# A change to a kernel

A Trainium2 kernel in raw Bass for eight cores. Each change is traced through the code before it is run; then its result is given, and at the end why.

## The inputs

From the reference program:

~~~python
D_MODEL = 1024
BATCH = 8
SEQ = 2048
DEPTH = 1
HEAD_DIM = 64
ATTN_HEADS = 8
DILATION_GROUPS = ((128, 1), (512, 4), (2048, 16))
N_GROUPS = len(DILATION_GROUPS)
ATTN_WIDTH = ATTN_HEADS * HEAD_DIM
QKV_WIDTH = N_GROUPS * ATTN_WIDTH
BLOCK = 128
ROPE_THETA = 10000.0
NEG_INF = -1e30
SSM_GROUP = 16
SSM_GROUPS = 32
SSM_WIDTH = SSM_GROUP * SSM_GROUPS
SSM_STATE = 64
DT_MIN = 1e-3
DT_MAX = 1e-1
N_BRANCH = 2
IN_WIDTH = 3 * QKV_WIDTH + SSM_WIDTH + N_BRANCH * D_MODEL
D_FF = -(-(8 * D_MODEL) // (3 * 256)) * 256
DN_ALPHA = (2.0 * DEPTH) ** 0.25
DN_BETA = (8.0 * DEPTH) ** -0.25
LN_EPS = 1e-5
def setup_inputs(seed: int = 0) -> dict:
    key = jax.random.key(seed)
    ks = jax.random.split(key, 24)
    f32 = jnp.float32
    L = DEPTH
    def nrm(k, shape, scale):
        return jax.random.normal(k, shape, f32) * scale
    x = jax.random.normal(ks[0], (BATCH, SEQ, D_MODEL), f32)
    w_in = nrm(ks[1], (L, D_MODEL, IN_WIDTH), D_MODEL ** -0.5)
    b_gate = nrm(ks[2], (L, N_BRANCH, D_MODEL), 0.02)
    w_attn_br = nrm(ks[3], (L, ATTN_WIDTH, D_MODEL), ATTN_WIDTH ** -0.5)
    w_ssm_br = nrm(ks[4], (L, SSM_WIDTH, D_MODEL), SSM_WIDTH ** -0.5)
    w_out = nrm(ks[5], (L, D_MODEL, D_MODEL), DN_BETA * D_MODEL ** -0.5)
    ssm_a_re = -0.5 + nrm(ks[6], (L, SSM_GROUPS, SSM_STATE), 0.01)
    ssm_a_im = (math.pi * jnp.arange(SSM_STATE, dtype=f32))[None, None, :] + nrm(ks[7], (L, SSM_GROUPS, SSM_STATE), 0.01)
    ssm_log_dt = jax.random.uniform(ks[8], (L, SSM_GROUPS), f32, math.log(DT_MIN), math.log(DT_MAX))
    ssm_b_re = nrm(ks[9], (L, SSM_GROUPS, SSM_STATE, SSM_GROUP), (2 * SSM_GROUP) ** -0.5)
    ssm_b_im = nrm(ks[10], (L, SSM_GROUPS, SSM_STATE, SSM_GROUP), (2 * SSM_GROUP) ** -0.5)
    ssm_c_re = nrm(ks[11], (L, SSM_GROUPS, SSM_GROUP, SSM_STATE), SSM_STATE ** -0.5)
    ssm_c_im = nrm(ks[12], (L, SSM_GROUPS, SSM_GROUP, SSM_STATE), SSM_STATE ** -0.5)
    ssm_d = nrm(ks[13], (L, SSM_WIDTH), 1.0)
    w_glu = nrm(ks[14], (L, SSM_WIDTH, 2 * SSM_WIDTH), SSM_WIDTH ** -0.5)
    ln1_g = 1.0 + nrm(ks[15], (L, D_MODEL), 0.02)
    ln1_b = nrm(ks[16], (L, D_MODEL), 0.02)
    w_ff_gate = nrm(ks[17], (L, D_MODEL, D_FF), D_MODEL ** -0.5)
    w_ff_up = nrm(ks[18], (L, D_MODEL, D_FF), D_MODEL ** -0.5)
    w_ff_down = nrm(ks[19], (L, D_FF, D_MODEL), DN_BETA * D_FF ** -0.5)
    ln2_g = 1.0 + nrm(ks[20], (L, D_MODEL), 0.02)
    ln2_b = nrm(ks[21], (L, D_MODEL), 0.02)
    return {"x": x, "w_in": w_in, "b_gate": b_gate, "w_attn_br": w_attn_br,
            "w_ssm_br": w_ssm_br, "w_out": w_out, "ssm_a_re": ssm_a_re,
            "ssm_a_im": ssm_a_im, "ssm_log_dt": ssm_log_dt, "ssm_b_re": ssm_b_re,
            "ssm_b_im": ssm_b_im, "ssm_c_re": ssm_c_re, "ssm_c_im": ssm_c_im,
            "ssm_d": ssm_d, "w_glu": w_glu, "ln1_g": ln1_g, "ln1_b": ln1_b,
            "w_ff_gate": w_ff_gate, "w_ff_up": w_ff_up, "w_ff_down": w_ff_down,
            "ln2_g": ln2_g, "ln2_b": ln2_b}
~~~

## The kernel

This version passes the check below. Parts that the changes do not touch are left out, as marked.

~~~python
import math
from contextlib import ExitStack
import numpy as np
import concourse.bass as bass
import concourse.mybir as mybir
from concourse.bass_utils import run_bass_kernel_spmd
F32 = mybir.dt.float32
BF16 = mybir.dt.bfloat16
I32 = mybir.dt.int32
AF = mybir.ActivationFunctionType
ALU = mybir.AluOpType
S_LEN = 2048
D = 1024
# ... lines 14 to 23 left out
def _consts():
    c = {}
    c["ident"] = np.eye(128, dtype=np.float32)
    half = 32
# ... lines 28 to 38 left out
def build_program():
    nc = bass.Bass("TRN2", target_bir_lowering=False)
    def din(name, shape, dt=F32):
        return nc.dram_tensor(name, list(shape), dt, kind="ExternalInput").ap()
# ... lines 43 to 59 left out
    w_fd_d = din("w_ff_down", [128, 22, D])
    out_d = nc.dram_tensor("out", [S_LEN, D], F32, kind="ExternalOutput").ap()
    hscr = nc.dram_tensor("hscr", [S_LEN, D], F32, kind="Internal").ap()
    mscr = nc.dram_tensor("mscr", [4, 128, 5, 2048], BF16, kind="Internal").ap()
    escr = nc.dram_tensor("escr", [4, 128, 2, 1024], F32, kind="Internal").ap()
    gtb = nc.dram_tensor("gtb", [8, 128, NKT, 2, 128], BF16, kind="Internal").ap()
    ffb = nc.dram_tensor("ffb", [11, 128, NKT, 2, 256], BF16, kind="Internal").ap()
    brb = nc.dram_tensor("brb", [128, 20, 1024], BF16, kind="Internal").ap()
    fdb = nc.dram_tensor("fdb", [128, 22, D], BF16, kind="Internal").ap()
    kscr = nc.dram_tensor("kscr", [32, 16, KROW], BF16, kind="Internal").ap()
    def at(name, word, shape, dt):
        return nc.alloc_sbuf_tensor_at(name, list(shape), dt, offset=SBUF0 + 4 * word)
    class Arena:
        def __init__(self, word):
            self.word = word
        def take(self, name, shape, dt):
            n = 1
            for v in shape[1:]:
                n *= v
            t = at(name, self.word, shape, dt)
            self.word += n // 2 if dt == BF16 else n
            assert SBUF0 + 4 * self.word <= 229368, name
            return t
    fixed = Arena(0)
    xT = fixed.take("xT", [128, NKT, S_LEN], BF16)
    ident = fixed.take("ident", [128, 128], BF16)
# ... lines 86 to 89 left out
    A0 = fixed.word
# ... lines 91 to 94 left out
    YgT = at("YgT", A0 + 4096, [128, 4, 4, 512], BF16)
    ar = Arena(A0 + 4096)
# ... lines 97 to 109 left out
    ECB = [at("ECB%d" % i, A0 + 2048 * i, [128, 2, 1024], F32) for i in range(2)]
# ... lines 111 to 114 left out
    W1B = [at("W1B%d" % i, A0 + 12288 + 1024 * i, [128, 2048], BF16) for i in range(2)]
    WDB = [at("WDB%d" % i, A0 + 14336 + 1024 * i, [128, 2048], BF16) for i in range(2)]
    GX = at("GX", A0 + 16384, [128, 2048], F32)
    GX2 = at("GX2", A0 + 29696, [128, 2048], F32)
    PEX, PTU, PKI = (at(nm, A0 + 16384 + 544 * i, [128, 32, 17], F32) for i, nm in enumerate(("PEX", "PTU", "PKI")))
# ... lines 120 to 125 left out
    ULB = [at("ULB%d" % i, A0 + 2048 + 512 * i, [128, 1024], BF16) for i in range(4)]
    KSB = at("KSB", A0 + 31744, [128, 4, 2, KROW], BF16)
    ar = Arena(A0 + 41984)
    X2 = ar.take("X2", [128, 32, 16], F32)
# ... lines 130 to 169 stand in the diff
    PSALL = es.enter_context(nc.psum_tensor("ps", [128, 8, 512], F32))
    PS = [PSALL[:, i, :] for i in range(8)]
    def sem(name):
        return es.enter_context(nc.semaphore(name))
    def sems(name, n):
        return [sem("%s%d" % (name, i)) for i in range(n)]
    d_ident, d_ssmc, d_rope = sem("d_ident"), sem("d_ssmc"), sem("d_rope")
    d_xin = sems("d_xin", 8)
    d_wqkv = sems("d_wqkv", 2)
    d_wu, d_wv0 = sem("d_wu"), sem("d_wv0")
# ... lines 180 to 186 stand in the diff
    d_ln1, d_ln2, d_wdn, d_wf = sem("d_ln1"), sem("d_ln2"), sem("d_wdn"), sems("d_wf", NWS)
    d_xj, d_hs, d_out, d_hj = sems("d_xj", 2), sems("d_hs", 4), sems("d_out", 2), sems("d_hj", 2)
    p_xt, a_xev = sem("p_xt"), sem("a_xev")
    g_vones = sem("g_vones")
    p_proj, v_rmul, v_q, g_q = sem("p_proj"), sem("v_rmul"), sem("v_q"), sem("g_q")
    p_v, a_vev = sem("p_v"), sem("a_vev")
    p_qk, a_exp, g_sel, p_pv, v_acc = sem("p_qk"), sem("a_exp"), sem("g_sel"), sem("p_pv"), sem("v_acc")
    a_nln, a_nexp, v_norm = sem("a_nln"), sem("a_nexp"), sem("v_norm")
    v_gen, a_gen = sem("v_gen"), sem("a_gen")
    p_u, a_uev, p_ul, a_ul = sem("p_u"), sem("a_uev"), sem("p_ul"), sem("a_ul")
# ... lines 197 to 203 stand in the diff
    p_wo, v_res, v_st, a_sq, v_nb, a_ln, v_lg, g_lb = (sem("p_wo"), sem("v_res"), sem("v_st"), sem("a_sq"),
                                                       sem("v_nb"), sem("a_ln"), sem("v_lg"), sem("g_lb"))
    a_hb, p_ht, v_ht = sem("a_hb"), sem("p_ht"), sem("v_ht")
    p_ff, a_sg, v_at, p_dn = sem("p_ff"), sem("a_sg"), sem("v_at"), sem("p_dn")
# ... lines 208 to 214 left out
    for it in range(6):
        for blk in range(16):
            count += len(key_blocks(it, blk))
# ... lines 218 to 223 stand in the diff
    def chunks(t, n):
        return t.rearrange("p (k c) -> p k c", k=n)
    V = {}
    def dve_program(e):
# ... lines 228 to 234 left out
        for it in range(6):
            for bi in range(16):
# ... lines 237 to 243 left out
                if it == 3:
                    for m in NORM_MUL.get(bi, ()):
                        norm_mul(e, 0, m)
                if it == 0 and bi == 0:
# ... lines 248 to 255 stand in the diff
        c, half = divmod(u, 2)
        n = it * 8 + c
        qk, tc = divmod(c, 4)
        ps = PS[2 * (c % 2) + half if it == 0 else 6 + half]
        csl = slice(tc * 512, (tc + 1) * 512)
        cs, sn = cosT[:, csl], sinT[:, csl]
        e.wait_ge(p_proj, 2 * n + half + 1)
        if half == 0:
            if n:
                e.wait_ge(v_q, n)
            e.tensor_tensor(out=RA[:], in0=ps, in1=cs, op=ALU.mult).then_inc(v_rmul, 1)
            if n >= 2:
                e.wait_ge(g_q, n - 1)
# ... lines 269 to 295 left out
        if (it, bi) in PHASE_STEPS:
# ... lines 297 to 303 left out
    def norm_mul(e, hq, m):
        if hq == 0 and m == 0:
            for i in range(2):
                e.wait_ge(d_es[i], 32)
        tc, pr = divmod(m, 2)
        csl = slice(tc * 512, (tc + 1) * 512)
        e.wait_ge(a_nexp, 8 * hq + m + 1)
        for i in range(2):
            e.tensor_tensor(out=attnT[64 * i:64 * i + 64, tc, 2 * hq + pr, :], in0=ACC[0:64, 2 * pr + i, csl],
                            in1=ZT[0:64, i, :], op=ALU.mult).then_inc(v_norm, 1)
    k = [0]
    def mark(ins):
        k[0] += 1
        return ins.then_inc(v_gen, 1)
# ... lines 318 to 320 left out
    def tt(e, out, in0, in1, op):
        own(e)
        mark(e.tensor_tensor(out=out, in0=in0, in1=in1, op=op))
    def ts(e, out, in0, s1, op0):
        own(e)
        mark(e.tensor_scalar(out=out, in0=in0, scalar1=s1, scalar2=None, op0=op0))
    def cp(e, out, in_):
        own(e)
        mark(e.tensor_copy(out=out, in_=in_))
    def magnitude(e, out, in_):
        own(e)
        mark(e.scalar_tensor_tensor(out=out, in0=in_, scalar=-1.0, in1=in_, op0=ALU.mult, op1=ALU.max))
# ... lines 333 to 345 left out
    def dve_prepare(e):
# ... lines 347 to 371 left out
        mark(e.reciprocal(out=sc(iDEN), in_=sc(iDEN)))
# ... lines 373 to 410 left out
        for q in range(4):
# ... lines 412 to 423 left out
            V["xr", q] = k[0]
# ... lines 425 to 427 left out
    def phases(e, q, step):
        ec = ECB[q % 2]
        if step == 0:
            if q >= 2:
                e.wait_ge(d_es[q % 2], 16)
            tt(e, ec[:, 1, :].rearrange("p (g c) -> p g c", g=8),
               CIDX.rearrange("p (o c) -> p o c", o=1).to_broadcast([128, 8, 128]),
               over_cols(TH16[:, 8 * q:8 * q + 8], 128), ALU.mult)
        elif step == 1:
            cp(e, ec[:, 0, :].bitcast(I32), ec[:, 1, :])
        elif step == 2:
            cp(e, ec[:, 0, :], ec[:, 0, :].bitcast(I32))
        else:
# ... lines 441 to 491 stand in the diff
            j = 4 * c + i
            for nh in range(2):
                hsl = slice(nh * 512, (nh + 1) * 512)
# ... lines 495 to 500 left out
                e.scalar_tensor_tensor(out=HT1[i][:, hsl], in0=XJ[j % 2][:, hsl], scalar=ALPHA, in1=PS[6 + nh],
# ... lines 502 to 505 left out
            for nh in range(2):
                e.bn_stats(out=STC[:, i, 6 * nh:6 * nh + 6], in_=HT1[i][:, nh * 512:(nh + 1) * 512]).then_inc(v_st, 1)
# ... lines 508 to 609 left out
    def pe_program(e):
# ... lines 611 to 616 left out
        for it in range(6):
            for bi in range(16):
# ... lines 619 to 622 left out
                    projection(e, it + 1, todo[1:])
                else:
# ... lines 625 to 632 stand in the diff
        for u in us:
            if u < 16:
# ... lines 635 to 637 left out
    def qk_proj(e, it, u):
        c, half = divmod(u, 2)
# ... lines 640 to 643 left out
        if it == 0:
            bank = 2 * (c % 2) + half
            if c >= 2:
                e.wait_ge(v_rmul, 4 * (n - 2) + 2 + 2 * half)
        else:
            bank = 6 + half
# ... lines 650 to 703 left out
    def pe_prepare(e):
        def transpose_x(j):
# ... lines 706 to 708 left out
            pst = PS[6 + j % 2].bitcast(BF16)
# ... lines 710 to 712 left out
        def input_map(q):
            e.wait_ge(v_gen, V["ls", q])
            for hb in range(2):
                if q:
                    e.wait_ge(a_w1, 2 * (q - 1) + hb + 1)
                pst = PS[2 + hb].bitcast(BF16)
                for i in range(8):
                    g8, mh = divmod(8 * hb + i, 2)
# ... lines 721 to 733 left out
        def chunk_inputs(q):
            e.wait_ge(a_uev, 16)
            for hb in range(2):
                n = 2 * q + hb
                e.wait_ge(*((a_xev, 16) if n < 2 else (a_ul, n - 1)))
                pst = PS[6 + hb].bitcast(BF16)
                for i in range(8):
                    g8, mh = divmod(8 * hb + i, 2)
# ... lines 742 to 769 left out
        for q in range(3):
            chunk_inputs(q)
# ... lines 772 to 836 stand in the diff
                    if f >= 2:
                        e.wait_ge(v_ys if which == 0 else a_glu, n - 1)
                    elif tc:
                        e.wait_ge(v_ma if which == 0 else v_ms, tc * 8 - 1 + f)
                    col = (f + 4 * which) * 128
                    for kt in range(4):
                        ins = e.matmul(PS[2 * (f % 2) + which], lhsT=Wglu[:, kt, col:col + 128], rhs=YgT[:, tc, kt, :],
                                       start=(kt == 0), stop=(kt == 3))
                    ins.then_inc(p_glu, 1)
            for dt in range(8):
                n = tc * 8 + dt
                if n < 8:
                    e.wait_ge(d_wgf[n % NWG], 16 * (n // NWG + 1))
                else:
                    e.wait_ge(d_wg[n % NWG], 16 * (n // NWG - (1 if n % NWG < 2 else 0)))
                for br in range(2):
# ... lines 853 to 856 left out
                    for kt in range(NKT):
                        ins = e.matmul(PS[4 + br], lhsT=WG[n % NWG][:, kt, br, :], rhs=xT[:, kt, csl],
                                       start=(kt == 0), stop=(kt == NKT - 1))
                    ins.then_inc(p_gate, 1)
                if dt < 2:
                    e.wait_ge(v_ys, tc * 4 + 3 + dt)
                else:
                    e.wait_ge(v_ma, n - 1)
                if n == 0:
                    e.wait_ge(d_wbr, 48)
                for kt in range(4):
                    ins = e.matmul(PS[2 * (n % 2)], lhsT=Wab[:, kt, dt * 128:(dt + 1) * 128], rhs=attnT[:, tc, kt, :],
                                   start=(kt == 0), stop=(kt == 3))
                ins.then_inc(p_ba, 1)
                e.wait_ge(*((v_ys, tc * 4 + 4) if dt < 2 else (v_ms, n - 1)))
                for kt in range(4):
                    ins = e.matmul(PS[1 + 2 * (n % 2)], lhsT=Wsb[:, kt, dt * 128:(dt + 1) * 128],
# ... lines 874 to 884 left out
    def mix_proj(e, c):
        if c == 0:
            e.wait_ge(d_wo, 16)
# ... lines 888 to 897 left out
    def h_transpose(e, c):
        for j in range(4 * c, 4 * c + 4):
# ... lines 900 to 904 left out
            pst = PS[4 + j % 2].bitcast(BF16)
# ... lines 906 to 944 left out
    def act_program(e):
        act_prepare(e)
        for it in range(6):
            for bi in range(16):
# ... lines 949 to 951 left out
                        if u >= 16:
                            values_out(e, it + 1, u - 16)
# ... lines 954 to 959 stand in the diff
                    e.wait_ge(v_gen, V["turn", q])
# ... lines 961 to 969 stand in the diff
        n = 16 * it + bi
        nk = len(key_blocks(it, bi))
        e.wait_ge(p_qk, n + 1)
        if n >= 2:
            e.wait_ge(p_pv, n - 1)
        e.activation(out=PB[bi % 2][:, :, 0:nk, :],
                     in_=PSALL[:, 0:4, 0:nk * 128].rearrange("p h (k q) -> p h k q", k=nk),
                     func=AF.Exp, scale=0.125).then_inc(a_exp, 1)
    def norm_exp(e, hq, m):
        tc, pr = divmod(m, 2)
        n = 8 * hq + m
        e.wait_ge(v_acc, 48 * (hq + 1))
        if n:
            e.wait_ge(a_nexp, n)
        e.activation(out=ZT[64:128, :, :], in_=ACC[64:128, 2 * pr:2 * pr + 2, tc * 512:(tc + 1) * 512],
                     func=AF.Ln).then_inc(a_nln, 1)
        e.wait_ge(a_nln, n + 1)
        if n:
            e.wait_ge(v_norm, 2 * n)
        e.activation(out=ZT[0:64, :, :], in_=ZT[64:128, :, :], func=AF.Exp, scale=-1.0).then_inc(a_nexp, 1)
# ... lines 990 to 994 left out
    def act_prepare(e):
# ... lines 996 to 1047 left out
        for s_ in range(16):
# ... lines 1049 to 1052 left out
            e.activation(out=U_sb[:, :, 15 - s_, :], in_=PS[s_ % 2].rearrange("p (g h) -> p g h", g=32),
                         func=AF.Copy).then_inc(a_uev, 1)
        for q in range(3):
            chunk_out(q)
# ... lines 1057 to 1074 stand in the diff
    def ln_norm(e, c, i):
        e.wait_ge(v_nb, 2 * c + 2)
        e.activation(out=HT1[i][:], in_=HT1[i][:], func=AF.Identity, scale=STC[:, i, 15:16],
                     bias=STC[:, i, 16:17]).then_inc(a_ln, 1)
    def ln_cast(e, c, i):
# ... lines 1080 to 1082 left out
        e.activation(out=HB[i][:], in_=HT1[i][:], func=AF.Copy).then_inc(a_hb, 1)
    def act_mix(e):
        for tc in range(4):
            for f in range(4):
# ... lines 1087 to 1090 left out
                elif tc:
# ... lines 1092 to 1133 left out
    def pool_program(e):
# ... lines 1135 to 1139 left out
        def load_qkv(it):
# ... lines 1141 to 1143 left out
            if it >= 2:
                e.wait_ge(p_v, 8 * (it - 1))
# ... lines 1146 to 1149 left out
        def copies(it):
            if it == 0:
                e.wait_ge(d_ks, 16 * 16)
                for lo, src in ((0, w_glu_d), (4, w_ab_d), (8, w_sb_d)):
                    e.dma_start(out=brb[:, lo:lo + 4, :], in_=src).then_inc(d_cb, 16)
            if it == 1:
# ... lines 1156 to 1164 stand in the diff
        for j in range(4, 8):
            load_x(j)
# ... lines 1167 to 1180 left out
        for it in range(6):
            for bi in range(16):
                mask(e, it, bi)
                if it < 5:
                    for u in units(bi):
                        if u < 16 and u % 2:
                            rope_add(e, it + 1, u // 2)
# ... lines 1188 to 1194 stand in the diff
        n = it * 8 + c
        qk, tc = divmod(c, 4)
        e.wait_ge(v_rmul, 4 * n + 4)
        e.tensor_tensor(out=(Qg if qk == 0 else Kg)[it % 2][:, 1, tc * 512:(tc + 1) * 512], in0=RC[n % 2][:],
                        in1=RD[n % 2][:], op=ALU.add).then_inc(g_q, 1)
    def mask(e, it, bi):
        e.wait_ge(a_exp, 16 * it + bi + 1)
        for ki, kb in enumerate(key_blocks(it, bi)):
# ... lines 1203 to 1206 left out
    def load_x_rows(e, j):
        if j >= 2:
            e.wait_ge(v_res, 2 * (j - 1))
        e.dma_start(out=XJ[j % 2][:], in_=x_tiles[j]).then_inc(d_xj[j % 2], 16)
    def ln_shift(e, c, i):
        j = 4 * c + i
        e.wait_ge(v_lg, j + 1)
        e.tensor_tensor(out=HT1[i][:], in0=HT1[i][:], in1=LN1[:, 1, :], op=ALU.add).then_inc(g_lb, 1)
# ... lines 1215 to 1225 stand in the diff
            e.dma_start(out=WG[n % NWG][:], in_=w_gate_d[n]).then_inc(d_wgf[n % NWG], 16)
        for n in range(6):
            load_wg(n)
        for tc in range(4):
            for dt in range(8):
                n = tc * 8 + dt
                e.wait_ge(v_ms, n + 1)
                if tc >= 2 and dt == 0:
                    e.wait_ge(p_wo, 8 * (tc - 1))
                e.tensor_tensor(out=MX[tc % 2][:, dt, :], in0=TM[n % 2][0][:], in1=TM[n % 2][1][:],
                                op=ALU.add).then_inc(g_mx, 1)
# ... lines 1237 to 1252 left out
    def pool_ffn(e):
        for j in range(16):
            e.wait_ge(v_lg, 17 + j)
            e.tensor_tensor(out=PRE[j % 2][:], in0=PRE[j % 2][:], in1=LN2[:, 1, :], op=ALU.add).then_inc(g_lb, 1)
            e.wait_ge(g_lb, 17 + j)
            e.dma_start(out=o_tiles[j], in_=PRE[j % 2][:]).then_inc(d_out[j % 2], 16)
    def sp_program(e):
# ... lines 1260 to 1264 left out
        e.wait_ge(v_gen, V["ls", 1])
        e.dma_start(out=cosT[:], in_=cos_d).then_inc(d_rope, 16)
# ... lines 1267 to 1280 stand in the diff
        store_chunk(1)
        store_chunk(2)
        store_maps(3)
        store_chunk(3)
        for q in range(4):
            e.wait_ge(v_gen, V["tap", q])
# ... lines 1287 to 1290 left out
        for q in range(4):
            wi = mscr[q, :, 3:5, :].rearrange("p a (g m c) -> p (a g) m c", g=4, m=2)
            for mh in range(2):
                for s_ in range(8):
                    o = (8 * mh + s_) * 16
                    e.dma_start(out=wi[16 * s_:16 * s_ + 16, :, mh, :],
                                in_=kscr[8 * q:8 * q + 8, :, o:o + 256].rearrange("g h c -> h g c")).then_inc(d_kx, 16)
        for q in range(4):
            e.wait_ge(a_ec, 2 * q + 2)
            e.dma_start(out=escr[q], in_=ECB[q % 2][:]).then_inc(d_es[q % 2], 16)
        for i in range(2):
            e.wait_ge(d_w1s[i], 32)
            e.wait_ge(d_wds[i], 32)
            e.wait_ge(d_es[i], 32)
# ... lines 1305 to 1326 stand in the diff
            e.wait_ge(d_wgf[n % NWG], 16 * (n // NWG + 1))
            e.dma_start(out=gtb[n], in_=WG[n % NWG][:]).then_inc(d_gs[n % NWG], 16)
        def load_wg(n):
            e.wait_ge(p_gate, 2 * (n - NWG) + 2)
            if n < 16:
                e.wait_ge(d_gs[(n - 8) % NWG], 16 * ((n - 8) // NWG + 1))
                if n < 14:
                    e.wait_ge(d_gs[n % NWG], 16 * ((n - NWG) // NWG + 1))
            e.dma_start(out=WG[n % NWG][:], in_=gtb[n % 8]).then_inc(d_wg[n % NWG], 16)
# ... lines 1336 to 1339 left out
        def load_h_rows(j):
            e.wait_ge(v_res, 32 + 2 * (j - 1) if j >= 2 else 32)
            e.wait_ge(d_hs[j % 4], 16 * (j // 4 + 1))
            e.dma_start(out=XJ[j % 2][:], in_=hscr[j * 128:(j + 1) * 128, :]).then_inc(d_hj[j % 2], 16)
# ... lines 1344 to 1349 stand in the diff
        store_wg(6)
        store_wg(7)
        for n in range(8, 32):
            load_wg(n)
            if n == 24:
                e.wait_ge(d_cf, 176)
                e.wait_ge(p_ba, 16)
                load_wf(0)
                load_wf(1)
        e.wait_ge(p_glu, 32)
        load_wf(2)
        load_wf(3)
        e.wait_ge(p_ba, 32)
        load_wf(4)
        load_wf(5)
        e.wait_ge(p_gate, 64)
        load_wf(6)
        e.wait_ge(d_cd, 32)
        e.wait_ge(p_bs, 32)
        e.wait_ge(v_ms, 32)
        e.wait_ge(g_mx, 32)
        e.dma_start(out=Wdn[:, 0:14, :], in_=fdb[:, 0:14, :]).then_inc(d_wdn, 16)
        loaded = 7
        for qt in range(4):
# ... lines 1374 to 1376 left out
            for kk in range(qt * 11, qt * 11 + 11):
# ... lines 1378 to 1380 left out
                if kk == 4:
                    e.wait_ge(p_wo, 32)
                    e.dma_start(out=Wdn[:, 14:22, :], in_=fdb[:, 14:22, :]).then_inc(d_wdn, 16)
# ... lines 1384 to 1440 left out
    for it in range(6):
# ... lines 1442 to 1468 left out
~~~

## The check

Each version is built for the chip and then run in the instruction-level simulator with its race detector on. The run must end, and the outputs must be finite and agree with the reference within bounds. A version can fail by a data race, a semaphore race, a deadlock, NaN or inf, wrong values, a read of memory that it has not written, or a refusal by the build. The simulator fills memory that was never written with NaN and refuses most reads of bytes that still belong to an earlier tile.

## Change 1, to the kernel above

~~~diff
--- before.py
+++ after.py
@@ -130,40 +130,41 @@
     Y1 = ar.take("Y1", [128, 32, 16], F32)
     Y2 = ar.take("Y2", [128, 32, 16], F32)
     PR = ar.take("PR", [128, 32, 17], F32)
-    MQ = [at("MQ%d" % i, A0 + o, [128, 5, 2048], BF16) for i, o in enumerate((16384, 23552))]
-    WI = [MQ[i][:, 3:5, :].rearrange("p a (g m c) -> p (a g) m c", g=4, m=2) for i in range(2)]
-    EQ = [at("EQ%d" % i, A0 + o, [128, 2, 1024], F32) for i, o in enumerate((21504, 33792))]
-    Ytok = at("Ytok", A0 + 28672, [128, 16, 128], BF16)
-    ar = Arena(A0 + 29696)
-    BM1 = ar.take("BM1", [128, 1024], F32)
-    BM2 = ar.take("BM2", [128, 1024], F32)
-    BSW = ar.take("BSW", [128, 1024], F32)
-    BGS = ar.take("BGS", [128, 1024], F32)
-    HP = at("HP", A0 + 35840, [128, 8, 128], BF16)
+    EQ = [at("EQ%d" % i, A0 + o, [128, 2, 1024], F32) for i, o in enumerate((19456, 33792))]
+    SCA = [at("SCA%d" % i, A0 + o, [128, 2, 2048], BF16) for i, o in enumerate((21504, 35840))]
+    SCB = [at("SCB%d" % i, A0 + o, [128, 3, 2048], BF16) for i, o in enumerate((23552, 26624))]
+    WI = [SCB[i][:, 1:3, :].rearrange("p a (g m c) -> p (a g) m c", g=4, m=2) for i in range(2)]
+    ar = Arena(A0 + 16384)
+    BM1 = ar.take("BM1", [128, 512], F32)
+    BM2 = ar.take("BM2", [128, 512], F32)
+    BGS = ar.take("BGS", [128, 512], F32)
+    HP = ar.take("HP", [128, 8, 128], BF16)
+    Ytok = ar.take("Ytok", [128, 16, 128], BF16)
     YS = [at("YS%d" % i, A0 + 16384 + 1024 * i, [128, 4, 512], BF16) for i in range(2)]
-    Wglu = at("Wglu", A0 + 12288, [128, 4, 1024], BF16)
-    Wab = at("Wab", A0 + 14336, [128, 4, 1024], BF16)
-    Wsb = at("Wsb", A0 + 36352, [128, 4, 1024], BF16)
+    Wglu = at("Wglu", A0 + 29696, [128, 4, 1024], BF16)
+    Wab = at("Wab", A0 + 31744, [128, 4, 1024], BF16)
+    Wsb = at("Wsb", A0 + 38400, [128, 4, 1024], BF16)
     Wo = at("Wo", A0 + 40448, [128, 8, 1024], BF16)
     MX = [at("MX%d" % i, A0 + o, [128, 8, 512], BF16) for i, o in enumerate((18432, 22016))]
     WG = [at("WG%d" % i, A0 + o, [128, NKT, 2, 128], BF16)
-          for i, o in enumerate((9216, 10240, 11264, 38400, 39424, 20480))]
+          for i, o in enumerate((20480, 9216, 10240, 11264, 36352, 37376))]
     NWG = 6
     GT = [[at("GT%d%d" % (i, b), A0 + 35328 + 512 * i + 256 * b, [128, 512], BF16) for b in range(2)] for i in range(2)]
-    TM = [[at("TM%d%d" % (i, b), A0 + 33280 + 1024 * i + 512 * b, [128, 512], F32) for b in range(2)] for i in range(2)]
+    TM = [[at("TM%d%d" % (i, b), A0 + (33792 + 1024 * i + 512 * b - 512 if i + b else 29184), [128, 512], F32)
+           for b in range(2)] for i in range(2)]
     LN1 = at("LN1", A0 + 24064, [128, 2, D], F32)
-    HT1 = [at("HT1%d" % i, A0 + 26112 + 1024 * i, [128, D], F32) for i in range(4)]
-    XJ = [at("XJ%d" % i, A0 + 30208 + 1024 * i, [128, D], F32) for i in range(2)]
-    HB = [at("HB%d" % i, A0 + o, [128, D], BF16) for i, o in enumerate((32256, 32768, 8192, 8704))]
+    HT1 = [at("HT1%d" % i, A0 + 12288 + 1024 * i, [128, D], F32) for i in range(4)]
+    XJ = [at("XJ%d" % i, A0 + 26112 + 1024 * i, [128, D], F32) for i in range(2)]
+    HB = [at("HB%d" % i, A0 + o, [128, D], BF16) for i, o in enumerate((28160, 28672, 8192, 8704))]
     DDG = at("DDG", A0 + 44544, [128, 4, 2, 16], F32)
     STC = at("STC", A0 + 44544, [128, 4, 17], F32)
     LN2 = at("LN2", A0 + 24064, [128, 2, D], F32)
     Wdn = at("Wdn", A0 + 33280, [128, 22, D], BF16)
     WF = [at("WF%d" % i, A0 + o, [128, NKT, 2, 256], BF16)
-          for i, o in enumerate((0, 4096, 12288, 6144, 2048, 14336, 10240))]
+          for i, o in enumerate((0, 4096, 29696, 6144, 2048, 31744, 10240))]
     NWS = 7
     AT = at("AT", A0 + 16384, [128, 22, 512], BF16)
-    PRE = [at("PRE%d" % i, A0 + 26112 + 1024 * i, [128, D], F32) for i in range(2)]
+    PRE = [at("PRE%d" % i, A0 + 12288 + 1024 * i, [128, D], F32) for i in range(2)]
     SG = at("SG", A0 + 9216, [128, 512], F32)
     ST = [at("ST%d" % i, A0 + 44616 + 32 * i, [128, 32], F32) for i in range(2)]
     es = ExitStack()
@@ -180,7 +181,7 @@
     d_prm, d_bc, d_ddg = sem("d_prm"), sem("d_bc"), sem("d_ddg")
     d_w1s, d_wds, d_uls, d_ks, d_es = sems("d_w1s", 2), sems("d_wds", 2), sems("d_uls", 4), sem("d_ks"), sems("d_es", 2)
     d_kx = sem("d_kx")
-    d_mq, d_eq = sems("d_mq", 2), sems("d_eq", 2)
+    d_ma, d_mb, d_eq = sems("d_ma", 2), sems("d_mb", 2), sems("d_eq", 2)
     d_wbr, d_wg, d_wo = sem("d_wbr"), sems("d_wg", NWG), sem("d_wo")
     d_wgf, d_gs = sems("d_wgf", NWG), sems("d_gs", NWG)
     d_cf, d_cd, d_cb = sem("d_cf"), sem("d_cd"), sem("d_cb")
@@ -197,7 +198,8 @@
     g_zero, p_w1, a_w1, p_km, a_km, a_wd = (sem("g_zero"), sem("p_w1"), sem("a_w1"),
                                                     sem("p_km"), sem("a_km"), sem("a_wd"))
     a_ec, g_hp0 = sem("a_ec"), sem("g_hp0")
-    p_bu, a_sw, p_y, a_gel, p_yt = sem("p_bu"), sem("a_sw"), sem("p_y"), sem("a_gel"), sem("p_yt")
+    p_bu, a_sw, p_y, a_gel, p_yt, a_yg = (sem("p_bu"), sem("a_sw"), sem("p_y"), sem("a_gel"), sem("p_yt"),
+                                           sem("a_yg"))
     p_glu, a_glu, v_ys = sem("p_glu"), sem("a_glu"), sem("v_ys")
     p_gate, a_gate, p_ba, p_bs, v_ma, v_ms, g_mx = (sem("p_gate"), sem("a_gate"), sem("p_ba"), sem("p_bs"),
                                                     sem("v_ma"), sem("v_ms"), sem("g_mx"))
@@ -218,6 +220,11 @@
             n_masks[it, blk] = count
     def units(bi):
         return range(3 * bi // 2, 3 * (bi + 1) // 2)
+    SCAN_STEPS = {1: ("s", 0), 2: ("s", 1), 3: ("y", 0), 4: ("s", 2), 5: ("y", 1), 6: ("t", 0), 7: ("s", 3),
+                  8: ("y", 2), 9: ("s", 4), 10: ("y", 3), 11: ("t", 1), 12: ("s", 5), 13: ("y", 4), 14: ("s", 6),
+                  15: ("y", 5)}
+    def scan_step(it, bi):
+        return SCAN_STEPS.get(bi, ("", 0)) if it == 5 else ("", 0)
     def block_cols(t, d, bi):
         r, b = divmod(bi, S_LEN // (128 * d))
         return t[:, b * 128 * d:(b + 1) * 128 * d].rearrange("p (a r) -> p a r", r=d)[:, :, r]
@@ -248,8 +255,14 @@
                     for i in range(2):
                         e.wait_ge(d_w1s[i], 32)
                         e.wait_ge(d_wds[i], 32)
+                kind, h = scan_step(it, bi - 1)
+                if kind == "s":
+                    states_out(e, h)
+                kind, h = scan_step(it, bi)
+                if kind == "s":
+                    states_scan(e, h)
                 accumulate(e, it, bi)
-        dve_scan(e)
+        dve_scan_end(e)
         dve_mix(e)
         dve_ffn(e)
     def rope(e, it, u):
@@ -441,51 +454,46 @@
             tt(e, ec[:, 1, :], ec[:, 1, :], ec[:, 0, :], ALU.subtract)
             magnitude(e, ec[:, 0, :], ec[:, 1, :])
             V["turn", q] = k[0]
-    def states_scan(e, q):
-        ec, es2 = EQ[q % 2][:, 0, :], EQ[q % 2][:, 1, :]
-        e.wait_ge(d_eq[q % 2], 16 * (q // 2 + 1))
-        e.wait_ge(p_bu, q + 1)
-        tt(e, BM1[:], PSALL[:, 0:2, :].rearrange("p b c -> p (b c)"), ec, ALU.mult)
-        tt(e, BM2[:], PSALL[:, 2:4, :].rearrange("p b c -> p (b c)"), es2, ALU.mult)
-        V["bm", q] = k[0]
+    def phase_tiles(h):
+        q, csl = h // 2, slice(512 * (h % 2), 512 * (h % 2) + 512)
+        return EQ[q % 2][:, 0, csl], EQ[q % 2][:, 1, csl]
+    def states_scan(e, h):
+        ec, es2 = phase_tiles(h)
+        e.wait_ge(d_eq[h // 2 % 2], 16 * (h // 4 + 1))
+        e.wait_ge(p_bu, h + 1)
+        if h == 0:
+            e.wait_ge(g_q, 48)
+        tt(e, BM1[:], PS[6], ec, ALU.mult)
+        tt(e, BM2[:], PS[7], es2, ALU.mult)
+        V["bm", h] = k[0]
         tt(e, BM1[:], BM1[:], BM2[:], ALU.add)
-        if q:
-            e.wait_ge(a_sw, 2 * q)
-        for g8 in range(8):
-            gg = 8 * q + g8
-            if g8 == 0:
+        for i in range(4):
+            gg = 4 * h + i
+            if i == 0:
                 own(e)
-            mark(e.tensor_tensor_scan(out=BGS[:, g8 * 128:(g8 + 1) * 128],
+            mark(e.tensor_tensor_scan(out=BGS[:, i * 128:(i + 1) * 128],
                                       data0=RHO16[:, gg:gg + 1].to_broadcast([128, 128]),
-                                      data1=BM1[:, g8 * 128:(g8 + 1) * 128], initial=0.0,
+                                      data1=BM1[:, i * 128:(i + 1) * 128], initial=0.0,
                                       op0=ALU.mult, op1=ALU.add))
-        V["scan", q] = k[0]
-    def states_out(e, q):
-        ec, es2 = EQ[q % 2][:, 0, :], EQ[q % 2][:, 1, :]
+        V["scan", h] = k[0]
+    def states_out(e, h):
+        ec, es2 = phase_tiles(h)
         tt(e, BM1[:], BGS[:], ec, ALU.mult)
-        e.wait_ge(a_sw, 2 * (q + 1))
-        tt(e, BM2[:], BSW[:], es2, ALU.mult)
-        if q:
-            e.wait_ge(p_y, 4 * q)
-        tt(e, HP[:, :, 1:128], BM1[:].rearrange("p (g c) -> p g c", g=8)[:, :, 0:127],
-           BM2[:].rearrange("p (g c) -> p g c", g=8)[:, :, 0:127], ALU.subtract)
-        V["hp", q] = k[0]
-    def y_out(e, q):
-        for hb in range(2):
-            e.wait_ge(p_yt, 2 * q + hb + 1)
-            cp(e, YgT[:, :, q, :].rearrange("p a (c t) -> p a c t", t=16)[:, :, :, 8 * hb:8 * hb + 8],
-               PS[6 + hb].bitcast(BF16).rearrange("p (t a c) -> p a c t", t=8, a=4))
-        V["yg", q] = k[0]
-    def dve_scan(e):
-        states_scan(e, 0)
-        for m in range(8):
+        e.wait_ge(a_sw, 2 * (h + 1))
+        tt(e, BM2[:], BM2[:], es2, ALU.mult)
+        if h >= 2:
+            e.wait_ge(p_y, 2 * (h - 1))
+        tt(e, HP[:, 4 * (h % 2):4 * (h % 2) + 4, 1:128], BM1[:].rearrange("p (g c) -> p g c", g=4)[:, :, 0:127],
+           BM2[:].rearrange("p (g c) -> p g c", g=4)[:, :, 0:127], ALU.subtract)
+        V["hp", h] = k[0]
+    def dve_scan_end(e):
+        norm_mul(e, 1, 0)
+        states_scan(e, 7)
+        for m in range(1, 3):
             norm_mul(e, 1, m)
-        states_out(e, 0)
-        for q in range(1, 4):
-            states_scan(e, q)
-            states_out(e, q)
-            y_out(e, q - 1)
-        y_out(e, 3)
+        states_out(e, 7)
+        for m in range(3, 8):
+            norm_mul(e, 1, m)
     MEAN, VAR, ROOT, RSTD, SHIFT = (STC[:, :, 12 + i] for i in range(5))
     def ln_stats(e, c):
         for i in range(4):
@@ -625,8 +633,19 @@
                     projection(e, it + 1, todo[1:])
                     if it < 5:
                         scores(e, it + 1, 0)
+                kind, n = scan_step(it, bi)
+                if kind == "s":
+                    chunk_states(e, n)
+                elif kind == "y":
+                    chunk_outputs(e, n)
+                elif kind == "t":
+                    turn_outputs(e, n)
                 values(e, it, bi)
-        pe_scan(e)
+        turn_outputs(e, 2)
+        chunk_states(e, 7)
+        chunk_outputs(e, 6)
+        chunk_outputs(e, 7)
+        turn_outputs(e, 3)
         pe_mix(e)
         pe_ffn(e)
     def projection(e, it, us):
@@ -772,65 +791,67 @@
         input_map(3)
         taps(3)
         chunk_inputs(3)
-    def pe_scan(e):
-        def chunk_states(q):
-            mq = MQ[q % 2]
-            e.wait_ge(d_mq[q % 2], 16 * (q // 2 + 1))
-            if q:
-                e.wait_ge(v_gen, V["bm", q - 1])
-            else:
-                e.wait_ge(a_exp, 96)
-            for g8 in range(8):
-                w = mq[:, 0, g8 * 256:(g8 + 1) * 256]
-                u = mq[:, 2, g8 * 256:(g8 + 1) * 256]
-                csl = slice((g8 % 4) * 128, (g8 % 4) * 128 + 128)
+    def chunk_states(e, h):
+        sca = SCA[h // 2 % 2]
+        if h % 2 == 0:
+            e.wait_ge(d_ma[h // 2 % 2], 32 * (h // 4 + 1))
+        if h == 0:
+            e.wait_ge(a_vev, 48)
+        elif h == 1:
+            e.wait_ge(v_gen, V["bm", 0])
+        elif h % 2 == 0 or h < 3:
+            e.wait_ge(a_gel, 2 * (h - 1))
+        else:
+            e.wait_ge(a_yg, h - 1)
+        for i in range(4):
+            g8 = 4 * (h % 2) + i
+            w = sca[:, 1, g8 * 256:(g8 + 1) * 256]
+            u = sca[:, 0, g8 * 256:(g8 + 1) * 256]
+            csl = slice(i * 128, i * 128 + 128)
+            for mh in range(2):
+                ins = e.matmul(PS[6][:, csl], lhsT=w[:, mh * 128:(mh + 1) * 128],
+                               rhs=u[:, mh * 128:(mh + 1) * 128], start=(mh == 0), stop=(mh == 1))
+            for half in range(2):
                 for mh in range(2):
-                    ins = e.matmul(PS[g8 // 4][:, csl], lhsT=w[:, mh * 128:(mh + 1) * 128],
-                                   rhs=u[:, mh * 128:(mh + 1) * 128], start=(mh == 0), stop=(mh == 1))
-                for half in range(2):
-                    for mh in range(2):
-                        ins = e.matmul(PS[2 + g8 // 4][64 * half:64 * half + 64, csl],
-                                       lhsT=w[:, mh * 128 + 64 * (1 - half):mh * 128 + 64 * (1 - half) + 64],
-                                       rhs=u[:, mh * 128:(mh + 1) * 128], start=(mh == 0), stop=(mh == 1),
-                                       tile_position=(0, 64 * half))
-            ins.then_inc(p_bu, 1)
-        chunk_states(0)
-        for q in range(4):
-            if q < 3:
-                chunk_states(q + 1)
-            mq = MQ[q % 2]
-            e.wait_ge(v_gen, V["hp", q])
-            if q == 0:
-                e.wait_ge(g_hp0, 1)
-            for gp in range(4):
-                if 4 * q + gp >= 2:
-                    e.wait_ge(a_gel, 4 * q + gp - 1)
-                else:
-                    e.wait_ge(v_acc, 96)
-                for i in range(2):
-                    g8 = gp * 2 + i
-                    osl = PS[4 + gp % 2][:, i * 256:(i + 1) * 256]
-                    u = mq[:, 2, g8 * 256:(g8 + 1) * 256]
-                    e.matmul(osl, lhsT=u[:, 0:128], rhs=WI[q % 2][:, g8, 0, :], start=True, stop=False)
-                    e.matmul(osl, lhsT=u[:, 128:256], rhs=WI[q % 2][:, g8, 1, :], start=False, stop=False)
-                    ins = e.matmul(osl, lhsT=HP[:, g8, :], rhs=mq[:, 1, g8 * 256:(g8 + 1) * 256], start=False, stop=True)
-                ins.then_inc(p_y, 1)
-            e.wait_ge(a_gel, 4 * (q + 1))
-            if q:
-                e.wait_ge(v_gen, V["yg", q - 1])
-            else:
-                e.wait_ge(a_vev, 48)
-            for hb in range(2):
-                pst = PS[6 + hb].bitcast(BF16)
-                for i in range(8):
-                    ins = e.transpose(pst[:, i * 128:(i + 1) * 128], Ytok[:, hb * 8 + i, :], ident[:])
-                ins.then_inc(p_yt, 1)
+                    ins = e.matmul(PS[7][64 * half:64 * half + 64, csl],
+                                   lhsT=w[:, mh * 128 + 64 * (1 - half):mh * 128 + 64 * (1 - half) + 64],
+                                   rhs=u[:, mh * 128:(mh + 1) * 128], start=(mh == 0), stop=(mh == 1),
+                                   tile_position=(0, 64 * half))
+        ins.then_inc(p_bu, 1)
+    def chunk_outputs(e, h):
+        q = h // 2
+        sca, scb = SCA[q % 2], SCB[q % 2]
+        if h % 2 == 0:
+            e.wait_ge(d_mb[q % 2], 16 * (q // 2 + 1))
+        e.wait_ge(v_gen, V["hp", h])
+        if h == 0:
+            e.wait_ge(g_hp0, 1)
+        if h < 7:
+            e.wait_ge(v_gen, V["bm", h + 1])
+        else:
+            e.wait_ge(a_gel, 14)
+        for gp in range(2):
+            for i in range(2):
+                g8 = 4 * (h % 2) + gp * 2 + i
+                osl = PS[6 + gp][:, i * 256:(i + 1) * 256]
+                u = sca[:, 0, g8 * 256:(g8 + 1) * 256]
+                e.matmul(osl, lhsT=u[:, 0:128], rhs=WI[q % 2][:, g8, 0, :], start=True, stop=False)
+                e.matmul(osl, lhsT=u[:, 128:256], rhs=WI[q % 2][:, g8, 1, :], start=False, stop=False)
+                ins = e.matmul(osl, lhsT=HP[:, g8, :], rhs=scb[:, 0, g8 * 256:(g8 + 1) * 256], start=False, stop=True)
+            ins.then_inc(p_y, 1)
+    def turn_outputs(e, q):
+        e.wait_ge(a_gel, 4 * (q + 1))
+        for hb in range(2):
+            pst = PS[6 + hb].bitcast(BF16)
+            for i in range(8):
+                ins = e.transpose(pst[:, i * 128:(i + 1) * 128], Ytok[:, hb * 8 + i, :], ident[:])
+            ins.then_inc(p_yt, 1)
     def pe_mix(e):
         def mixing(tc):
             csl = slice(tc * 512, (tc + 1) * 512)
             if tc == 0:
                 e.wait_ge(d_wbr, 16)
-                e.wait_ge(v_gen, V["yg", 3])
+                e.wait_ge(a_yg, 8)
             for f in range(4):
                 n = tc * 4 + f
                 for which in range(2):
@@ -954,6 +975,13 @@
                 if it == 3:
                     for m in NORM_LN.get(bi, ()):
                         norm_exp(e, 0, m)
+                kind, h = scan_step(it, bi - 1)
+                if kind == "s":
+                    swap(e, h)
+                elif kind == "y":
+                    gelu(e, h)
+                elif kind == "t":
+                    y_out(e, h)
                 if (it, bi) in PHASE_SINES:
                     q = PHASE_SINES[it, bi]
                     ec = ECB[q % 2]
@@ -961,9 +989,17 @@
                     e.activation(out=ec[:, 1, :], in_=ec[:, 1, :], func=AF.Sin, scale=SGN).then_inc(a_ec, 1)
                     e.activation(out=ec[:, 0, :], in_=ec[:, 0, :], func=AF.Sin, scale=-TWO_PI,
                                  bias=math.pi / 2).then_inc(a_ec, 1)
-        for m in range(8):
+        gelu(e, 5)
+        norm_exp(e, 1, 0)
+        y_out(e, 2)
+        norm_exp(e, 1, 1)
+        swap(e, 7)
+        gelu(e, 6)
+        norm_exp(e, 1, 2)
+        gelu(e, 7)
+        y_out(e, 3)
+        for m in range(3, 8):
             norm_exp(e, 1, m)
-        act_scan(e)
         act_mix(e)
         act_ffn(e)
     def exponential(e, it, bi):
@@ -1057,18 +1093,27 @@
         input_map_out(3)
         taps_out(3)
         chunk_out(3)
-    def act_scan(e):
-        for q in range(4):
-            e.wait_ge(v_gen, V["scan", q])
-            e.activation(out=BSW[0:64, :], in_=BGS[64:128, :], func=AF.Copy).then_inc(a_sw, 1)
-            e.activation(out=BSW[64:128, :], in_=BGS[0:64, :], func=AF.Copy).then_inc(a_sw, 1)
-            for gp in range(4):
-                e.wait_ge(p_y, 4 * q + gp + 1)
-                if q and gp == 0:
-                    e.wait_ge(p_yt, 2 * q)
-                e.activation(out=Ytok[:].rearrange("p t (g h) -> p g t h", g=8)[:, gp * 2:gp * 2 + 2, :, :],
-                             in_=PS[4 + gp % 2].rearrange("p (k t h) -> p k t h", k=2, t=16),
-                             func=AF.Gelu_apprx_tanh).then_inc(a_gel, 1)
+    def swap(e, h):
+        e.wait_ge(v_gen, V["scan", h])
+        e.activation(out=BM2[0:64, :], in_=BGS[64:128, :], func=AF.Copy).then_inc(a_sw, 1)
+        e.activation(out=BM2[64:128, :], in_=BGS[0:64, :], func=AF.Copy).then_inc(a_sw, 1)
+    def gelu(e, h):
+        for gp in range(2):
+            e.wait_ge(p_y, 2 * h + gp + 1)
+            if h >= 2 and h % 2 == 0 and gp == 0:
+                e.wait_ge(p_yt, h)
+            g8 = 4 * (h % 2) + 2 * gp
+            e.activation(out=Ytok[:].rearrange("p t (g h) -> p g t h", g=8)[:, g8:g8 + 2, :, :],
+                         in_=PS[6 + gp].rearrange("p (k t h) -> p k t h", k=2, t=16),
+                         func=AF.Gelu_apprx_tanh).then_inc(a_gel, 1)
+    def y_out(e, q):
+        if q == 0:
+            e.wait_ge(v_q, 48)
+        for hb in range(2):
+            e.wait_ge(p_yt, 2 * q + hb + 1)
+            e.activation(out=YgT[:, :, q, :].rearrange("p a (c t) -> p a c t", t=16)[:, :, :, 8 * hb:8 * hb + 8],
+                         in_=PS[6 + hb].bitcast(BF16).rearrange("p (t a c) -> p a c t", t=8, a=4),
+                         func=AF.Copy).then_inc(a_yg, 1)
     def ln_root(e, c):
         e.wait_ge(v_st, 13 * c + 13)
         e.activation(out=ROOT, in_=ROOT, func=AF.Sqrt).then_inc(a_sq, 1)
@@ -1156,9 +1201,9 @@
                 e.dma_start(out=brb[:, 12:20, :], in_=w_out_d).then_inc(d_cb, 16)
             for kk in {1: (0, 1), 2: (2, 3, 4, 5), 3: (6, 7, 8, 9), 4: (10,)}.get(it, ()):
                 e.dma_start(out=ffb[kk], in_=w_ff_d[kk]).then_inc(d_cf, 16)
-            if it >= 4:
-                fsl = slice(11 * (it - 4), 11 * (it - 3))
-                e.dma_start(out=fdb[:, fsl, :], in_=w_fd_d[:, fsl, :]).then_inc(d_cd, 16)
+            if it == 4:
+                e.dma_start(out=fdb[:, 0:11, :], in_=w_fd_d[:, 0:11, :]).then_inc(d_cd, 16)
+                e.dma_start(out=fdb[:, 11:22, :], in_=w_fd_d[:, 11:22, :]).then_inc(d_cd, 16)
         for j in range(4):
             load_x(j)
         e.dma_start(out=WB[0][:, :, 512:768], in_=w_qkv_d[0][:, :, 512:768]).then_inc(d_wv0, 16)
@@ -1188,7 +1233,11 @@
                 if bi == 0:
                     if it < 4:
                         load_qkv(it + 2)
-                    copies(it)
+                    if it < 5:
+                        copies(it)
+                    else:
+                        e.wait_ge(g_q, 48)
+                        e.memset(HP[:, :, 0:1], 0.0).then_inc(g_hp0, 1)
         pool_mix(e)
         pool_ffn(e)
     def rope_add(e, it, c):
@@ -1215,11 +1264,13 @@
         e.wait_ge(g_lb, j + 1)
         e.dma_start(out=hscr[j * 128:(j + 1) * 128, :], in_=HT1[i][:]).then_inc(d_hs[i], 16)
     def pool_mix(e):
-        e.wait_ge(v_norm, 32)
-        e.memset(HP[:, :, 0:1], 0.0).then_inc(g_hp0, 1)
         def load_wg(n):
-            if n == 5:
+            if n == 0:
                 e.wait_ge(p_y, 12)
+            if n == 1:
+                e.wait_ge(v_norm, 32)
+            if n == 4:
+                e.wait_ge(p_y, 16)
             if n >= NWG:
                 e.wait_ge(p_gate, 2 * (n - NWG) + 2)
                 e.wait_ge(d_gs[n % NWG], 16)
@@ -1267,14 +1318,14 @@
         e.dma_start(out=sinT[:], in_=sin_d).then_inc(d_rope, 16)
         def store_maps(q):
             e.wait_ge(a_w1, 2 * q + 2)
-            e.dma_start(out=mscr[q, :, 0, :], in_=W1B[q % 2][:]).then_inc(d_w1s[q % 2], 16)
+            e.dma_start(out=mscr[q, :, 1, :], in_=W1B[q % 2][:]).then_inc(d_w1s[q % 2], 16)
             e.wait_ge(a_wd, q + 1)
-            e.dma_start(out=mscr[q, :, 1, :], in_=WDB[q % 2][:]).then_inc(d_wds[q % 2], 16)
+            e.dma_start(out=mscr[q, :, 2, :], in_=WDB[q % 2][:]).then_inc(d_wds[q % 2], 16)
         def store_chunk(q):
             for hb in range(2):
                 n = 2 * q + hb
                 e.wait_ge(a_ul, n + 1)
-                e.dma_start(out=mscr[q, :, 2, hb * 1024:(hb + 1) * 1024], in_=ULB[n % 4][:]).then_inc(d_uls[n % 4], 16)
+                e.dma_start(out=mscr[q, :, 0, hb * 1024:(hb + 1) * 1024], in_=ULB[n % 4][:]).then_inc(d_uls[n % 4], 16)
         for q in range(3):
             store_maps(q)
         store_chunk(0)
@@ -1305,22 +1356,31 @@
         for i in range(4):
             e.wait_ge(d_uls[i], 32)
         e.wait_ge(d_kx, 64 * 16)
-        for q in range(4):
-            if q == 0:
-                e.wait_ge(v_q, 48)
-                e.wait_ge(g_q, 48)
-                e.wait_ge(p_v, 48)
-            elif q == 1:
-                e.wait_ge(p_pv, 80)
-            else:
+        def load_phases(q):
+            e.dma_start(out=EQ[q % 2][:], in_=escr[q]).then_inc(d_eq[q % 2], 16)
+            e.dma_start(out=SCA[q % 2][:, 0, :], in_=mscr[q, :, 0, :]).then_inc(d_ma[q % 2], 16)
+        def load_input_map(q):
+            e.dma_start(out=SCA[q % 2][:, 1, :], in_=mscr[q, :, 1, :]).then_inc(d_ma[q % 2], 16)
+        def load_kernels(q):
+            e.dma_start(out=SCB[q % 2][:], in_=mscr[q, :, 2:5, :]).then_inc(d_mb[q % 2], 16)
+        e.wait_ge(p_v, 40)
+        load_phases(0)
+        e.wait_ge(p_v, 48)
+        load_input_map(0)
+        e.wait_ge(p_qk, 80)
+        load_kernels(0)
+        e.wait_ge(p_pv, 80)
+        for q in range(1, 4):
+            if q >= 2:
                 e.wait_ge(p_y, 4 * (q - 1))
-            e.dma_start(out=MQ[q % 2][:], in_=mscr[q]).then_inc(d_mq[q % 2], 16)
-            e.dma_start(out=EQ[q % 2][:], in_=escr[q]).then_inc(d_eq[q % 2], 16)
-            if q == 2:
-                e.wait_ge(v_norm, 32)
-                e.wait_ge(d_cb, 64)
-                e.dma_start(out=Wglu[:], in_=brb[:, 0:4, :]).then_inc(d_wbr, 16)
+            load_phases(q)
+            load_input_map(q)
+            load_kernels(q)
+        e.wait_ge(p_qk, 96)
+        e.wait_ge(d_cb, 64)
+        e.dma_start(out=Wglu[:], in_=brb[:, 0:4, :]).then_inc(d_wbr, 16)
         e.dma_start(out=Wab[:], in_=brb[:, 4:8, :]).then_inc(d_wbr, 16)
+        e.wait_ge(p_pv, 96)
         e.dma_start(out=Wsb[:], in_=brb[:, 8:12, :]).then_inc(d_wbr, 16)
         lnt_v = lnt_d.rearrange("p (k d) -> p k d", k=4)
         def store_wg(n):
@@ -1344,6 +1404,7 @@
         for n in range(6):
             store_wg(n)
             if n == 2:
+                e.wait_ge(v_norm, 32)
                 e.dma_start(out=Wo[:], in_=brb[:, 12:20, :]).then_inc(d_wo, 16)
         e.wait_ge(p_y, 16)
         e.dma_start(out=LN1[:], in_=lnt_v[:, 0:2, :]).then_inc(d_ln1, 16)
~~~

### Trace

1. The hunks in order.
 - Tiles, in words past A0: EQ0/1, SCA0/1, SCB0/1, WI, BM1, BM2, BGS, HP, Ytok, Wglu, Wab, Wsb, WG, TM, HT1, XJ, HB, PRE and slots 2 and 5 of WF move. MQ and BSW go. Wdn, LN1, LN2, AT, MX and GT keep their addresses.
 - Semaphores: d_mq splits into d_ma and d_mb; a_yg is new.
 - `SCAN_STEPS` spreads eight half-steps of the scan over the blocks of it == 5.
 - DVE, PE and ACT: `states_scan`, `states_out`, `chunk_states`, `chunk_outputs`, `turn_outputs`, `swap`, `gelu` and `y_out` now all use banks 6 and 7.
 - Pool: the fdb copies and the HP memset move, and load_wg gets new waits.
 - SP: the rows of mscr are reordered, the loads are split, and Wglu, Wab, Wsb and Wo get other waits.

2. Banks 6 and 7 on PE. The order is s0 s1 y0 s2 y1 t0 s3 y2 s4 y3 t1 s5 y4 s6 y5 t2 s7 y6 y7 t3.
 - s1 waits V["bm",0], after s0's banks are read. y0 waits V["bm",1].
 - s2 waits a_gel 2 (gelu 0). t0 waits a_gel 4. s3 waits a_yg 2 (y_out 0).
 - s4 waits a_gel 6, s5 a_yg 4, s6 a_gel 10, s7 a_yg 6, y7 a_gel 14 and t3 a_gel 16.
 Each wait names the last reader of the bank, so no reader is overtaken.

3. Can the three engines stall one another?
 - At bi=4 PE's s2 needs gelu(0). ACT runs that at bi=4 after the exponential, which needs p_qk and an older p_pv. The lines that issue scores ahead in that loop are partly left out.
 - At the tail ACT runs gelu(5), norm_exp(1,0), y_out(2), norm_exp(1,1), swap(7). DVE runs norm_mul(1,0), then scan 7. s7 needs a_yg 6 from y_out(2), which precedes swap(7).
 - norm_exp(1,2) needs v_norm 20, from norm_mul(1,1), which follows scan 7. Then come norm_mul(1,2), states_out(7), y7 and gelu(7).
 No cycle shows.

4. DVE and ACT buffers in the scan. swap(h) writes BM2 after V["scan",h], which follows the DVE read of BM2 in `tt(e, BM1[:], BM1[:], BM2[:], ALU.add)`. states_out(h) waits a_sw 2(h+1) before it uses BM2, and the next scan overwrites BGS only after that. The HP half is reused after p_y 2(h-1), that is after y(h-2). Ytok is rewritten for even h after p_yt h. These hold.

5. mscr rows: store_chunk writes row 0, W1 row 1, WD row 2, and the kernels rows 3:5. SCA takes rows 0 and 1, with `w = sca[:, 1` and `u = sca[:, 0`. SCB takes 2:5, with `scb[:, 0` as WD and WI at 1:3. The data meet their names. d_ma receives two increments of 16 for each q, and PE waits for 32 or 64, so each wait asks for the full total. The Trainium skill's page on DMA says that only the full count means the data has landed; these waits respect that.

6. The scan's new places. EQ0 is 19456..21504, SCA0 21504..23552, SCB0 23552..26624, SCB1 26624..29696, EQ1 33792..35840 and SCA1 35840..37888. These tiles are disjoint. The attention tiles beneath them are declared in lines left out. The waits p_v 40, p_v 48, p_qk 80 and p_pv 80 are shaped as if WB, Q/K and V were freed in turn, but that cannot be confirmed.

7. The mixing tiles.
 - YS 16384..18432, MX0 18432..20480, WG0 20480..21504, MX1 22016..24064, LN1 24064..26112, XJ 26112..28160, HB0/1 28160..29184, TM00 29184..29696.
 - Wglu 29696..31744, Wab 31744..33792, then TM01, TM10 and TM11 33792..35328, GT 35328..36352, WG4 and WG5 36352..38400, Wsb 38400..40448, Wo 40448..44544.
 No two overlap. WG0 waits p_y 12, which follows hp 5, the last use of EQ0. WG4 waits p_y 16.

8. The feed-forward tiles, in the same words. WF has the shape [128, NKT, 2, 256] in BF16. With NKT = 1024/128 = 8 that is 4096 elements, or 2048 words. The slots are 0..2048, 4096..6144, 29696..31744, 6144..8192, 2048..4096, 31744..33792 and 10240..12288. Wdn is [128, 22, D] in BF16: 22·1024/2 = 11264 words from 33280, ending at 44544, where STC begins. So is WF[5] clear of Wdn? It ends at 33792 and Wdn begins at 33280. They share 512 words: row 0 of Wdn, and kt 6 and 7 of WF[5]. Before the change WF[5] was at 14336..16384, clear of Wdn.

9. Does a wait keep the two apart in time? SP runs `e.wait_ge(p_ba, 32)`, load_wf(4), load_wf(5), `e.wait_ge(p_gate, 64)`, load_wf(6), then waits d_cd, p_bs, v_ms and g_mx, and issues `e.dma_start(out=Wdn[:, 0:14, :]`. None of these is d_wf[5], nor any progress of the feed-forward matmuls that read WF[5]. So the fill of WF[5] and the fill of Wdn row 0 write the same bytes with nothing between their completions. Both are issued from SP, but the Trainium skill's DMA page says that two DMAs through one engine or queue are not ordered without a completion wait.

10. Could the reader be ordered instead? Slot 5 holds kk=5, read by PE in the first quarter's gate and up products. Its load is issued before the Wdn load, and SP goes on to Wdn without waiting for that read. PE's own feed-forward lines are left out. A PE wait on d_wdn before kk=5 would still leave the two DMA writes unordered, and PE would then find Wdn's row in WF[5]. Slot 5 is also refilled for kk=12 and later while Wdn must stay resident for four quarters, so the values are wrong as well on any order.

11. Remaining moves. Wab and WF[5] share an address, and load_wf(5) follows p_ba 32. WF[2] over Wglu follows p_glu 32. WF[6] over WG2 and WG3 follows p_gate 64. PRE on HT1 is the same pairing as before. The copies to fdb give d_cd 32, both at it == 4. These are closed.

12. Weighing. The scan's interleaving is consistently guarded. The clash of WF[5] with Wdn is arithmetic on printed lines and occurs on every run. Wrong values would also follow, but the run meets first the unordered writes to 33280..33792 and PE's reads of them, which the race detector watches. The forecast is a data race between the loads of WF[5] and Wdn.

Verdict before the run: it fails with a data race (chance of passing: 4 in 100).

### Result

The version failed with a semaphore race.

~~~text
SemaphoreRace: PE (I-7041) waits for semaphore $136 d_wbr >= 16, which can be met by SP (I-13105) (incremented it to 16) and also by SP (I-13108) (incremented it to 48): on hardware the wait may pass after either.
~~~

## Trying a fix

PE's `e.wait_ge(d_wbr, 16)` guards Wglu, but three SP loads add 16 each to that semaphore: Wglu (I-13105, to 16), Wab, and Wsb (I-13108, to 48). Nothing waits for Wglu's completion before Wsb is issued, and Wsb waits only for `p_pv` 96, which PE reaches before this wait, so Wsb's increment is ordered neither after the wait nor after Wglu's. The change set it off by moving Wglu's load from before the q = 3 loads to behind them. The wait has to ask for the whole total, 48; all three loads precede the mixing, so no SP split or extra semaphore is needed. Steps 8 to 10 found another fault: WF[5] ends at 33792 over Wdn's start, 33280. Slots 29184 and 31232 fill the gap exactly. WF[2] then covers TM00, so its load must follow Pool's last read.

~~~diff
--- before.py
+++ after.py
@@ -162,5 +162,5 @@
     Wdn = at("Wdn", A0 + 33280, [128, 22, D], BF16)
     WF = [at("WF%d" % i, A0 + o, [128, NKT, 2, 256], BF16)
-          for i, o in enumerate((0, 4096, 29696, 6144, 2048, 31744, 10240))]
+          for i, o in enumerate((0, 4096, 29184, 6144, 2048, 31232, 10240))]
     NWS = 7
     AT = at("AT", A0 + 16384, [128, 22, 512], BF16)
@@ -851,5 +851,5 @@
             csl = slice(tc * 512, (tc + 1) * 512)
             if tc == 0:
-                e.wait_ge(d_wbr, 16)
+                e.wait_ge(d_wbr, 48)
                 e.wait_ge(a_yg, 8)
             for f in range(4):
@@ -1419,4 +1419,5 @@
                 load_wf(1)
         e.wait_ge(p_glu, 32)
+        e.wait_ge(g_mx, 32)
         load_wf(2)
         load_wf(3)
~~~

The wait for 48 counts every increment of d_wbr, so none is left to race. It cannot deadlock on `p_pv` 96, which PE completes earlier. WF[2] takes 29184..31232 and WF[5] 31232..33280, clear of HB and Wdn; `p_glu` 32, `p_ba` 32 and the new `g_mx` 32 cover Wglu, Wab and TM00. SP already needed `g_mx` 32 before Wdn. The main risk is a hidden clash with attention tiles declared in left-out lines. Chance of passing: 77 in 100.

The patched version passed the check.

The patched version passed in the simulator; it was not run on a chip. The patch cures the partial count. It gives up overlap: the first gated product also waits for Wab and Wsb, and `load_wf(3)` waits for `g_mx` 32, though only slot 2 covers TM00. The overlap of WF[5] with Wdn is gone by the arithmetic, but no run reported it and no hunk was tested alone.

## Why change 1 failed

The rule comes from the wait semantics: an increment that a wait does not count is safe if ordered after the wait or after the increments it counted. With DMAs in flight on one semaphore, a partial count does not say which landed. On a chip the matmuls could read a Wglu not fully landed; not run.

The earlier kernel had the same wait for 16, with the wait for `p_y` 8 and the q = 3 loads between Wglu and Wab. The printed lines show no completion wait on SP there either, but PE waited for the q = 3 load of MQ, which SP issued behind Wglu, before it reached the wait for 16.

For WF[5] the rule is that tiles sharing bytes need disjoint live ranges and ordered writes.

The trace in hindsight. No step examined the waits on `d_wbr`. Step 5 applied the full-count rule to `d_ma` ("each wait asks for the full total") and stopped there. Step 7 placed Wglu, Wab and Wsb by address only. The three increments and the wait for 16 were all printed, so the partial count could be seen before the run.

Steps 8 and 9 are arithmetically right, with no completion wait between the printed loads. The failing run stopped before showing this, and the patched version does not have it: its slot 5 ends at 33280.

Step 12 ranked wrongly. It put that clash first, although PE meets the `d_wbr` wait in `mixing(0)`, before the printed Wdn load, which waits for `p_bs` 32. Step 1 also has slips that do not bear on the failure: EQ1 stays at 33792, `states_out` and `swap` touch no bank, and `SCAN_STEPS` holds seven `s` steps, with s7 after the loop.

To carry over. When a change moves DMA issues next to each other, list every increment of each semaphore they share: a wait below the total may not identify which load landed; it does if each later increment is ordered after that wait or after the increments that it counts. Check it before ranking later memory overlaps.
